# A change to a kernel

A Trainium2 kernel in raw Bass. Each change is traced through the code before it is run; then its result is given, and at the end why.

## The inputs

From the reference program:

~~~python
D_MODEL = 1024
BATCH = 1
SEQ = 256
DEPTH = 2
N_MIXERS = 2
N_POOL_LAYERS = (DEPTH + 1) // 2
N_ATTN_LAYERS = DEPTH // 2
POOL_WINDOWS = (2, 4, 8, 16)
N_POOL_GROUPS = len(POOL_WINDOWS)
POOL_GROUP_DIM = D_MODEL // N_POOL_GROUPS
HEAD_DIM = 64
N_Q_HEADS = D_MODEL // HEAD_DIM
N_KV_HEADS = 4
GQA_GROUP = N_Q_HEADS // N_KV_HEADS
WINDOW = 128
BLOCK = 128
ROPE_THETA = 500000.0
ROT_DIM = HEAD_DIM // 4
D_FF = 2816
LN_EPS = 1e-5
DEEPNORM_ALPHA = (2 * DEPTH) ** 0.25
DEEPNORM_BETA = (8 * DEPTH) ** -0.25
NEG_INF = -1e30
kernel_name = "hybrid_pool_swa_sink_macaron_deepnorm"
_drawn_inputs = setup_inputs
def setup_inputs(seed: int = 0) -> dict:
    key = jax.random.key(seed)
    ks = jax.random.split(key, 16)
    f32 = jnp.float32
    D, F = D_MODEL, D_FF
    QKV = (N_Q_HEADS + 2 * N_KV_HEADS) * HEAD_DIM
    x = jax.random.normal(ks[0], (BATCH, SEQ, D), f32)
    offs = jax.random.randint(ks[1], (BATCH, 1), 0, 1024, dtype=jnp.int32)
    positions = jnp.arange(SEQ, dtype=jnp.int32)[None, :] + offs
    ln_g = 1.0 + 0.02 * jax.random.normal(ks[2], (DEPTH, 3, D), f32)
    ln_b = 0.02 * jax.random.normal(ks[3], (DEPTH, 3, D), f32)
    ffn_w_gate = jax.random.normal(ks[4], (DEPTH, 2, D, F), f32) * D ** -0.5
    ffn_w_up = jax.random.normal(ks[5], (DEPTH, 2, D, F), f32) * D ** -0.5
    ffn_w_down = jax.random.normal(ks[6], (DEPTH, 2, F, D), f32) * (F ** -0.5 * DEEPNORM_BETA)
    pool_w = jax.random.normal(ks[7], (N_POOL_LAYERS, N_POOL_GROUPS, POOL_GROUP_DIM, POOL_GROUP_DIM), f32) * (POOL_GROUP_DIM ** -0.5 * DEEPNORM_BETA)
    pool_b = 0.01 * jax.random.normal(ks[8], (N_POOL_LAYERS, D), f32)
    pool_scale = 1.0 + 0.1 * jax.random.normal(ks[9], (N_POOL_LAYERS, D), f32)
    attn_w_qkv = jax.random.normal(ks[10], (N_ATTN_LAYERS, D, QKV), f32) * D ** -0.5
    attn_b_qkv = 0.01 * jax.random.normal(ks[11], (N_ATTN_LAYERS, QKV), f32)
    attn_sinks = 0.5 * jax.random.normal(ks[12], (N_ATTN_LAYERS, N_Q_HEADS), f32)
    attn_w_o = jax.random.normal(ks[13], (N_ATTN_LAYERS, N_Q_HEADS * HEAD_DIM, D), f32) * ((N_Q_HEADS * HEAD_DIM) ** -0.5 * DEEPNORM_BETA)
    attn_b_o = 0.01 * jax.random.normal(ks[14], (N_ATTN_LAYERS, D), f32)
    return {"x": x, "positions": positions, "ln_g": ln_g, "ln_b": ln_b,
            "ffn_w_gate": ffn_w_gate, "ffn_w_up": ffn_w_up, "ffn_w_down": ffn_w_down,
            "pool_w": pool_w, "pool_b": pool_b, "pool_scale": pool_scale,
            "attn_w_qkv": attn_w_qkv, "attn_b_qkv": attn_b_qkv, "attn_sinks": attn_sinks,
            "attn_w_o": attn_w_o, "attn_b_o": attn_b_o}
def setup_inputs(seed=0):
    import zlib
    import numpy as np
    out = dict(_drawn_inputs(seed))
    spreads = {}
    factors = {'pool_b': 8.0, 'attn_b_qkv': 8.0, 'attn_sinks': 8.0, 'attn_b_o': 8.0}
    for name, (base, spread) in spreads.items():
        noise = np.random.default_rng([zlib.crc32(name.encode()), seed]).standard_normal(out[name].shape)
        drawn = base * np.exp(spread * noise) if base else spread * noise
        out[name] = __import__('jax').numpy.asarray(drawn.astype(out[name].dtype))
    for name, factor in factors.items():
        out[name] = (out[name] * factor).astype(out[name].dtype)
    return out
~~~

## The kernel

This version passes the check below. Parts that the changes do not touch are left out, as marked.

~~~python
import math
from contextlib import ExitStack
import numpy as np
import concourse.bass as bass
from concourse import mybir
P = 128
D = 1024
S = 256
F = 2816
KT = D // P
TT = S // P
UNITS = F // P
# ... lines 13 to 23 left out
SCALE = HD ** -0.5
# ... lines 25 to 27 left out
POOL_UNITS = 2
WO_UNITS = 8
RAW_UNITS = 2
G0 = [0, UNITS, 2 * UNITS, 3 * UNITS + QKV_UNITS]
D0 = [0, UNITS + POOL_UNITS, 2 * UNITS + POOL_UNITS, 3 * UNITS + POOL_UNITS + WO_UNITS]
G_QKV = 3 * UNITS
D_POOL = UNITS
D_WO = 3 * UNITS + POOL_UNITS
# ... lines 36 to 38 left out
D_SLOTS = 4
T_EVENT = {1: 1, 2: 2, 3: 3, 4: 4}
FFN_NORM = [0, 2, 3, 5]
FFN_EVENT = [0, 1, 2, 4]
QKV_EVENT = 3
def trunk_kernel(nc, x, positions, ln_g, ln_b, w_gate, w_up, w_down, pool_w, pool_b, pool_scale,
# ... lines 45 to 51 left out
    with ExitStack() as ctx:
        def sb(name, shape, dt=f32):
            return ctx.enter_context(nc.sbuf_tensor(name, shape, dt))
        def sem(name):
            return ctx.enter_context(nc.semaphore(name))
        raw_g = sb("raw_g", [P, 2, 2, 2048])
        raw_d = sb("raw_d", [P, 2, 2, 1024])
# ... lines 59 to 62 left out
        xT_hi = sb("xT_hi", [P, KT, S], f32r)
        xT_lo = sb("xT_lo", [P, KT, S], f32r)
        hT_hi = sb("hT_hi", [P, D_SLOTS, S], f32r)
        hT_lo = sb("hT_lo", [P, D_SLOTS, S], f32r)
        xn = sb("xn", [P, TT, D])
        ax = sb("ax", [P, TT, D])
        xf = sb("xf", [P, TT, KT, P])
# ... lines 70 to 72 left out
        aux = sb("aux", [P, 2560])
        cst = sb("cst", [P, 4, P])
        lnT = sb("lnT", [P, 2, 6, KT])
        lnrow = ax[0:6 * KT, 1, 0:2 * P].rearrange("p (a c) -> p a c", a=2)
        stats = sb("stats", [P, 2, 6])
        mv = sb("mv", [P, 2, 2])
        rstd = sb("rstd", [P, 2, 2])
        mhalf = sb("mhalf", [P, 1])
        pos_i = sb("pos_i", [P, TT], i32)
        ang = sb("ang", [P, 8, TT, HALF])
        invf = sb("invf", [P, HALF])
        rot = sb("rot", [P, TT, 3, HALF])
        sinkb = sb("sinkb", [P, NQ])
        sm = sb("sm", [P, 2, 6, 4])
# ... lines 87 to 93 stand in the diff
        pT = [gb[:, i, :].rearrange("p (b h q) -> p b h q", b=2, h=4) for i in range(2)]
        ps = ctx.enter_context(nc.psum_tensor("ps", [P, 8, 512], f32))
        ACC = [[ps[:, 2 * t + h, :] for h in range(2)] for t in range(TT)]
        WORK = 4
        g_in = [sem("g_in0"), sem("g_in1")]
        d_in = [sem("d_in0"), sem("d_in1")]
        g_hi_done = sem("g_hi_done")
        g_lo_done = sem("g_lo_done")
        d_hi_done = sem("d_hi_done")
        d_lo_done = sem("d_lo_done")
        d_scaled = sem("d_scaled")
        g_used = sem("g_used")
        d_used = sem("d_used")
# ... lines 107 to 110 left out
        acc_done = sem("acc_done")
        stat_done = sem("stat_done")
        var_done = sem("var_done")
# ... lines 114 to 120 stand in the diff
        u_done = sem("u_done")
        u_hi_done = sem("u_hi_done")
        u_lo_done = sem("u_lo_done")
        axb_done = sem("axb_done")
        bs_done = sem("bs_done")
        x_in = [sem("x_in0"), sem("x_in1")]
# ... lines 127 to 129 left out
        aux_in = sem("aux_in")
# ... lines 131 to 133 left out
        lnT_done = sem("lnT_done")
# ... lines 135 to 158 left out
        def after(eng, s, value):
            if not isinstance(value, int) or value > 0:
                eng.wait_ge(s, value)
        def raw_unit(G, half):
            c = raw_g[:, (G // 2) % 2, half, :].rearrange("p (k f) -> p k f", k=KT)
            return c[:, :, (G % 2) * P:(G % 2 + 1) * P]
        def raw_qkv(G, half):
            return raw_g[:, (G // 2) % 2, G % 2, half * 1024:(half + 1) * 1024].rearrange("p (k f) -> p k f", k=KT)
        def g_half(buf, X, half):
# ... lines 168 to 178 stand in the diff
        @block.sync
        def _(sp):
            gate_v = w_gate.rearrange("l i (k p) f -> (l i) p k f", p=P)
# ... lines 182 to 186 left out
            def load_ffn(f, c, it):
                C, E = G0[f] // 2 + c, D0[f] // 2 + c
                if c == 2:
                    sp.wait_ge(g_used, G0[f] + RAW_UNITS)
# ... lines 191 to 198 left out
                for m in range(2):
                    sp.dma_start(raw_d[:, E % 2, m, :], down_v[f, :, bass.ds(2 * c + m + 4 * it, 1), :].rearrange("p a d -> p (a d)")).then_inc(d_in[E % 2], 16)
            def load_d(E, srcs):
                after(sp, d_lo_done, 2 * (E - 1))
                for m, src in enumerate(srcs):
                    dst = raw_d[:, E % 2, m, :]
                    sp.dma_start(dst.rearrange("p (g d) -> p g d", g=4) if len(src.shape) == 3 else dst, src).then_inc(d_in[E % 2], 16)
            sp.dma_start(cst[:, :, :], masks.rearrange("m p q -> p m q")).then_inc(cst_in, 16)
            for t in range(TT):
                sp.dma_start(xn[:, t, :], x[0, t * P:(t + 1) * P, :]).then_inc(x_in[t], 16)
            for f in range(FFNS):
# ... lines 210 to 216 left out
                if f == 2:
                    for i, j in enumerate((2, 0, 1)):
                        C = G_QKV // 2 + i
# ... lines 220 to 227 left out
            for t in range(TT):
                for h in range(2):
                    sp.wait_ge(y_done, 2 * t + h + 1)
                    sp.dma_start(out[0, t * P:(t + 1) * P, 512 * h:512 * (h + 1)], xn[:, t, 512 * h:512 * (h + 1)]).then_inc(out_done, 16)
            sp.wait_ge(out_done, 64)
        @block.gpsimd
        def _(gp):
            gp.dma_start(band[:, :, :], bands.rearrange("g p c -> p g c")).then_inc(band_in, 16)
            for j in range(HALF):
                gp.memset(invf[:, j:j + 1], float(np.float32(THETA) ** np.float32(-2.0 * j / ROT)))
            gp.memset(mhalf[:, :], -0.5).then_inc(consts, 1)
            gp.memset(kT[:, :, :, :], 0.0).then_inc(kz_done, 1)
            gp.dma_start(aux[:, 0:D], pool_scale[0:1, :].to_broadcast([P, D])).then_inc(aux_in, 16)
            gp.dma_start(aux[:, D:2 * D], pool_b[0:1, :].to_broadcast([P, D])).then_inc(aux_in, 16)
            gp.wait_ge(aux_in, 32)
            gp.tensor_tensor(aux[:, D:2 * D], aux[:, D:2 * D], aux[:, 0:D], ALU.mult).then_inc(bs_done, 1)
            for n in range(6):
                if n > 0:
                    gp.wait_ge(ax_done, 2 * n + 2)
                if n == 4:
# ... lines 248 to 266 stand in the diff
                if n == 3:
                    gp.wait_ge(aux_in, 64)
                    for t in range(TT):
                        gp.wait_ge(ax_done, 2 * (n + 1) + t + 1)
                        gp.tensor_tensor(ax[:, t, :], ax[:, t, :], aux[:, 1536:2560], ALU.add).then_inc(axb_done, 1)
        def attention_act(act, g_split, d_split):
            def wo_split(k):
                d_split(D_WO + k)
            def transposed(chunk):
                for t in range(TT):
                    act.wait_ge(qkT_ps, 2 * chunk + t + 1)
                    bank = ps[:, WORK + 2 + t, :].rearrange("p (a s) -> p a s", a=4)
                    if chunk == 0:
# ... lines 280 to 282 left out
                        act.activation(kT[HD:P, :, 1, t * P:(t + 1) * P], bank[HD:P], ACT.Copy).then_inc(qkT_done, 1)
                    else:
                        act.activation(qT[:, 4 * chunk - 4:4 * chunk, t * P:(t + 1) * P], bank, ACT.Copy).then_inc(qkT_done, 1)
            def diag(i):
                g, n = TASKS[i]
                if n == 1:
                    act.wait_ge(s_done, i + 1)
                    after(act, pT_ps, i - 1)
                    act.activation(sc[i % 2][:, :, :], two_banks[:, :, P:2 * P], ACT.Copy).then_inc(diag_done, 1)
            def exps(i):
                act.wait_ge(m_done, i + 1)
                for h in range(4):
                    act.activation(sc[i % 2][:, h, :], sc[i % 2][:, h, :], ACT.Exp, bias=sm[:, i % 2, 1, h:h + 1],
                                   scale=SCALE, accum_out=sm[:, i % 2, 3, h:h + 1])
                act.activation(sm[:, i % 2, 4, :], sm[:, i % 2, 2, :], ACT.Exp).then_inc(e_done, 1)
            def pT_copy(i):
                if TASKS[i][1] == 0:
                    act.wait_ge(pT_ps, i + 1)
                    act.activation(pT[i % 2][:, 1], ps[:, WORK + 2, :].rearrange("p (h q) -> p h q", h=4), ACT.Copy).then_inc(pT_a, 1)
            def o_hi(i):
                g, n = TASKS[i]
                act.wait_ge(oT_ps, i + 1)
                bank = ps[:, WORK + 3, :].rearrange("p (a e q) -> p a e q", a=2, e=2)
                act.activation(xT_hi[0:HD, 2 * g:2 * g + 2, n * P:(n + 1) * P], bank[0:HD, :, 0, :], ACT.Copy)
                act.activation(xT_hi[HD:P, 2 * g:2 * g + 2, n * P:(n + 1) * P], bank[HD:P, :, 1, :], ACT.Copy).then_inc(oT_hi_done, 1)
            act.wait_ge(qkv_sb, 1)
            act.activation(kd[:, :, :, 1, :], kd[:, :, :, 0, :], ACT.Copy)
            act.activation(vd[:, :, :, 1, :], vd[:, :, :, 0, :], ACT.Copy).then_inc(dup_done, 1)
# ... lines 311 to 321 left out
            for i in range(len(TASKS)):
# ... lines 323 to 326 left out
                pT_copy(i)
                if i + 1 < len(TASKS):
                    exps(i + 1)
# ... lines 330 to 337 stand in the diff
                X, G, src = split_unit(f, u)
                act.wait_ge(g_in[(G // 2) % 2], 32 * (G // 4 + 1) + 32 * it)
                after(act, g_used, (G0[f] + u - 3 if f is not None and u < 4 else G - 1) + 4 * it)
                for half in range(2):
                    act.activation(g_half(g_hi, X, half), src(G, half), ACT.Copy).then_inc(g_hi_done, 1)
            def d_split(E, it=0):
                act.wait_ge(d_in[(E // 2) % 2], 32 * (E // 4 + 1) + 32 * it)
                after(act, d_used, E - D_SLOTS + 1 + 4 * it)
                act.activation(d_hi[:, E % D_SLOTS, :], raw_d[:, (E // 2) % 2, E % 2, :], ACT.Copy).then_inc(d_hi_done, 1)
            def silu_of(f, u, it=0):
                act.wait_ge(g_used, G0[f] + u + 1 + 4 * it)
                act.activation(silu[:, u % 2, :], ps[:, WORK + u % 2, 0:S], ACT.Silu).then_inc(silu_done, 1)
            def h_hi_of(f, u, it=0):
                act.wait_ge(hf_done, UNITS * f + u + 1 + 4 * it)
# ... lines 352 to 404 stand in the diff
            turn, parts = 2.0 * math.pi, []
            for i in range(4):
                grid = 2.0 ** (9 + 11 * i)
                part = math.floor(turn * grid) / grid if i < 3 else float(np.float32(turn))
                parts.append(part)
# ... lines 410 to 412 left out
            link(dve.tensor_copy(ang[:, 7, :, 0], pos_i[:, :]))
# ... lines 414 to 431 left out
        def attention_dve(dve, link, note, g_split, d_split):
# ... lines 433 to 459 left out
            def scores(i):
                g, n = TASKS[i]
                s = sc[i % 2]
                if n == 0:
                    dve.wait_ge(s_done, i + 1)
                    after(dve, pT_ps, i - 1)
                    ins = dve.tensor_tensor(s[:, :, :], ps[:, WORK, :].rearrange("p (h j) -> p h j", h=4),
                                            cst[:, 1:2, :].to_broadcast([P, 4, P]), ALU.add)
                else:
                    dve.wait_ge(diag_done, g + 1)
                    ins = dve.copy_predicated(s[:, :, :], cst[:, 2:3, :].bitcast(i32).to_broadcast([P, 4, P]), two_banks[:, :, 0:P])
# ... lines 471 to 477 left out
                dve.tensor_scalar(st[:, 1, :], st[:, 5, :], -1.0, None, ALU.mult).then_inc(m_done, 1)
            def probabilities(i):
# ... lines 480 to 483 left out
                dve.tensor_tensor(sc[i % 2][:, :, :], sc[i % 2][:, :, :], st[:, 0, :].rearrange("p (h a) -> p h a", a=1).to_broadcast([P, 4, P]), ALU.mult).then_inc(p_done, 1)
            def pT_masked(i):
                if TASKS[i][1] == 1:
# ... lines 487 to 489 left out
                    dve.tensor_tensor(pT[i % 2][:, 0], src, prevT[:, :, :].to_broadcast([P, 4, P]), ALU.mult).then_inc(pT_v, 1)
            def o_lo(i):
                g, n = TASKS[i]
                dve.wait_ge(oT_hi_done, i + 1)
                bank = ps[:, WORK + 3, :].rearrange("p (a e q) -> p a e q", a=2, e=2)
# ... lines 495 to 498 left out
            dve.wait_ge(aux_in, 64)
# ... lines 500 to 509 left out
            d_split(D_WO + 3)
            scores(0)
            for i in range(len(TASKS)):
# ... lines 513 to 515 left out
                pT_masked(i)
                if i == 0:
                    chunk(2)
# ... lines 519 to 526 stand in the diff
            def note(ins):
                count[0] += 1
                ins.then_inc(order, 1)
                return count[0]
            def link(ins):
                dve.wait_ge(order, note(ins))
            def g_split(f, u, it=0):
                X, G, src = split_unit(f, u)
                for half in range(2):
                    dve.wait_ge(g_hi_done, 2 * X + half + 1 + 8 * it)
                    dve.tensor_tensor(g_half(g_lo, X, half), src(G, half), g_half(g_hi, X, half).bitcast(f32), ALU.subtract).then_inc(g_lo_done, 1)
            def d_split(E, it=0):
                dve.wait_ge(d_hi_done, E + 1 + 4 * it)
                dve.tensor_tensor(d_lo[:, E % D_SLOTS, :], raw_d[:, (E // 2) % 2, E % 2, :], d_hi[:, E % D_SLOTS, :].bitcast(f32), ALU.subtract).then_inc(d_lo_done, 1)
            def h_of(f, u, it=0):
                dve.wait_ge(silu_done, UNITS * f + u + 1 + 4 * it)
                dve.tensor_tensor(hf[:, u % 2, :], silu[:, u % 2, :], ps[:, WORK + u % 2, S:2 * S], ALU.mult).then_inc(hf_done, 1)
            def h_lo_of(f, u, it=0):
                dve.wait_ge(h_hi_done, UNITS * f + u + 1 + 4 * it)
                slot = (D0[f] + u) % D_SLOTS
# ... lines 547 to 584 stand in the diff
                    at = slice(4 * q, 4 * q + 4), slice(t * P, (t + 1) * P)
                    dve.tensor_tensor(xT_lo[:, at[0], at[1]], xf[:, t, at[0], :], xT_hi[:, at[0], at[1]].bitcast(f32),
                                      ALU.subtract).then_inc(x_lo_done, 1)
# ... lines 588 to 596 stand in the diff
            dve.tensor_copy(lnT[:, :, :, :].rearrange("p a n k -> p (a n k)"), ps[:, 7, 0:96]).then_inc(lnT_done, 1)
            for t in range(TT):
                channel_major(0, t)
# ... lines 600 to 692 stand in the diff
                        k, E = 2 * g + j, D_POOL + j
                        if t == 0:
                            pe.wait_ge(u_lo_done, g + 1)
                            if g == 0:
                                pe.wait_ge(d_lo_done, E + 1)
                        tok = slice(t * P, (t + 1) * P)
# ... lines 699 to 705 stand in the diff
            def qkv(c, half, t, used=False):
                X = X_QKV + 2 * c + half
                bank = ps[:, (2 * c + t) % 4, :]
# ... lines 709 to 715 left out
                for j in range(4):
                    w_hi, w_lo = (b[:, X % G_SLOTS, 512 * j:512 * (j + 1)] for b in (g_hi, g_lo))
                    k = 4 * half + j
                    x_hi, x_lo = xT_hi[:, k, tok], xT_lo[:, k, tok]
                    ins = pe.matmul(bank, x_hi, w_hi, start=k == 0, stop=False)
                    if j == 0 and used:
                        ins.then_inc(g_used, 1)
                    pe.matmul(bank, x_hi, w_lo, start=False, stop=False)
                    last = pe.matmul(bank, x_lo, w_hi, start=False, stop=k == KT - 1)
                return last
# ... lines 726 to 732 stand in the diff
                if c == 2:
                    pe.wait_ge(oT_lo_done, 1)
                for t in range(TT):
                    for j in range(4):
                        src = kd[:, t, j, :, :].rearrange("p e d -> p (e d)") if c == 0 else xn[:, t, 512 * (c - 1) + P * j:512 * (c - 1) + P * (j + 1)]
                        last = pe.transpose(ps[:, WORK + 2 + t, P * j:P * (j + 1)], src, ident)
                    last.then_inc(qkT_ps, 1)
            def scores(i):
                g, n = TASKS[i]
                if i == 0:
                    pe.wait_ge(qkT_done, 4)
                    pe.wait_ge(hf_done, 3 * UNITS)
# ... lines 745 to 760 left out
            def values(i):
                g, n = TASKS[i]
                pe.wait_ge(pT_a if n == 0 else pT_v, g + 1)
                after(pe, oT_lo_done, i)
                o = ps[:, WORK + 3, :]
                own = pT[i % 2][:, 1].rearrange("p h q -> p (h q)")
                prev = pT[i % 2][:, 0].rearrange("p h q -> p (h q)")
                v = [vd[:, t, g, :, :].rearrange("p e d -> p (e d)") for t in range(TT)]
# ... lines 769 to 786 stand in the diff
            qkv(0, 1, 0).then_inc(qkv_done, 1)
            qkv(0, 0, 1).then_inc(g_used, 1)
            qkv(0, 1, 1).then_inc(qkv_done, 1)
# ... lines 790 to 801 left out
            for i in range(len(TASKS)):
# ... lines 803 to 808 left out
                probs_T(i)
                if i >= 2:
# ... lines 811 to 819 stand in the diff
            def three(out_, l_hi, l_lo, r_hi, r_lo, start, stop):
                pe.matmul(out_, l_hi, r_hi, start=start, stop=False)
                pe.matmul(out_, l_hi, r_lo, start=False, stop=False)
                return pe.matmul(out_, l_lo, r_hi, start=False, stop=stop)
            def gate_up_raw(f, u, t):
                e, G = FFN_EVENT[f], G0[f] + u
                if u == 0 and t == 0:
                    pe.wait_ge(g_in[(G // 2) % 2], 32 * (G // 4 + 1))
# ... lines 828 to 834 stand in the diff
                    last.then_inc(g_used, 1)
            def gate_up(f, u, it=0):
                X = X0[f] + u
                pe.wait_ge(g_lo_done, 2 * X + 2 + 8 * it)
                pe.wait_ge(hf_done, UNITS * f + u - 1 + 4 * it)
                for m in range(2):
                    for k in range(KT):
                        if u == RAW_UNITS and m == 0 and k == 0:
                            pe.wait_ge(x_lo_done, 4 * FFN_EVENT[f] + 4)
                        w_hi, w_lo = g_half(g_hi, X, m)[:, k, :], g_half(g_lo, X, m)[:, k, :]
                        last = three(ps[:, WORK + u % 2, m * S:(m + 1) * S], w_hi, w_lo,
                                     xT_hi[:, k, :], xT_lo[:, k, :], k == 0, k == KT - 1)
                last.then_inc(g_used, 1)
            def down(E, l_hi, l_lo, ts, first, final, it=0):
                if ts[0] == 0:
                    pe.wait_ge(d_lo_done, E + 1 + 4 * it)
                for t in ts:
                    for h in range(2):
# ... lines 853 to 874 stand in the diff
                            last.then_inc(d_used, used)
                    last.then_inc(tr_done, 1)
            pe.wait_ge(cst_in, 16)
            pe.wait_ge(small_in, 64)
            for a in range(2):
                last = pe.transpose(ps[:, 7, 48 * a:48 * (a + 1)], lnrow[:, a, :], ident[0:48, 0:48])
            last.then_inc(lnT_ps, 1)
            pe.wait_ge(lnT_done, 1)
            for f in range(FFNS):
# ... lines 884 to 891 left out
                with pe.Fori(0, (UNITS - 6) // 4) as it:
                    for u in range(2, 6):
                        gate_up(f, u, it)
                        ffn_down(f, u - 1, it=it)
                last_u = UNITS - 4
                gate_up(f, last_u)
                ffn_down(f, last_u - 1)
                gate_up(f, last_u + 1)
                ffn_down(f, last_u, (0,))
                gate_up(f, last_u + 2)
                ffn_down(f, last_u + 1, (0,))
# ... lines 903 to 912 stand in the diff
                    attention_pe(pe, three, down, transposes)
_INS = ["x", "positions", "ln_g", "ln_b", "ffn_w_gate", "ffn_w_up", "ffn_w_down", "pool_w", "pool_b", "pool_scale",
        "attn_w_qkv", "attn_b_qkv", "attn_sinks", "attn_w_o", "attn_b_o"]
def pool_bands():
    full = np.zeros((4, S, S), np.float64)
    for g, win in enumerate(WINDOWS):
        for s in range(S):
            lo = max(s + 1 - win, 0)
# ... lines 921 to 927 stand in the diff
    return np.stack([eye, (j > q) * NEG, j > q, j >= q]).astype(np.float32)
def kernel(**inputs):
# ... lines 930 to 934 left out
    for name, a in named:
        a = np.ascontiguousarray(a)
        arrays[f"in_{name}"] = a
        args.append(nc.dram_tensor(f"in_{name}", a.shape, mybir.dt.from_np(a.dtype), kind="ExternalInput").ap())
    args.append(nc.dram_tensor("out_y", (1, S, D), mybir.dt.float32, kind="ExternalOutput").ap())
# ... lines 940 to 942 left out
~~~

## The check

Each version is built for the chip and then run in the instruction-level simulator with its race detector on. The run must end, and the outputs must be finite and agree with the reference within bounds. A version can fail by a data race, a semaphore race, a deadlock, NaN or inf, wrong values, a read of memory that it has not written, or a refusal by the build. The simulator fills memory that was never written with NaN and refuses most reads of bytes that still belong to an earlier tile. The race detector takes semaphore waits and drains, with what follows from them, as order. Queue order serves between TensorE's matmuls and transposes, except in the row-tile case below; on another engine it does not order a compute instruction's write after an earlier compute instruction's read, whatever the distance. It also counts as data races, when nothing orders them, two engines on one PSUM bank and 32-partition quadrant, reads included; two matmuls from different row tiles of one tiling mode into one bank and quadrant; and two Pool instructions in which different Q7 cores both read or both write the same 16 partitions, the cores being counted from each operand's start partition. A wait on an engine's compute instruction covers its earlier compute instructions. Most reads of SBUF or PSUM bytes last written under another tensor's name are refused, padding included.

## Change 1, to the kernel above

~~~diff
--- before.py
+++ after.py
@@ -87,7 +87,7 @@
         vd = sb("vd", [P, TT, NKV, 2, HD])
         qT = sb("qT", [P, KT, S])
         kT = sb("kT", [P, NKV, 2, S])
-        band = qT[:, :, :].rearrange("p k s -> p (k s)")[:, 0:4 * 272].rearrange("p (g c) -> p g c", g=4)
+        band = qT[:, :, :].rearrange("p k s -> p (k s)")[:, 0:4 * 384].rearrange("p (g c) -> p g c", g=4)
         kd = xf[:, 0].rearrange("p k s -> p (k s)").rearrange("p (t g e d) -> p t g e d", t=TT, g=NKV, e=2)
         sc = [silu[:, :, :].rearrange("p a s -> p (a s)").rearrange("p (h j) -> p h j", h=4),
               hf[:, :, :].rearrange("p a s -> p (a s)").rearrange("p (h j) -> p h j", h=4)]
@@ -114,7 +114,8 @@
         rstd_done = sem("rstd_done")
         xn_done = sem("xn_done")
         tr_done = sem("tr_done")
-        xf_done = sem("xf_done")
+        xf_lo_done = sem("xf_lo_done")
+        xf_up_done = sem("xf_up_done")
         x_hi_done = sem("x_hi_done")
         x_lo_done = sem("x_lo_done")
         ax_done = sem("ax_done")
@@ -168,11 +169,8 @@
             return buf[:, X % G_SLOTS, half * 1024:(half + 1) * 1024].rearrange("p (k f) -> p k f", k=KT)
         def split_unit(f, u):
             return (X_QKV + u, G_QKV + u, raw_qkv) if f is None else (X0[f] + u, G0[f] + u, raw_unit)
-        def ahead(f, u):
-            if u + 2 < UNITS:
-                return f, u + 2
-            return None if f == 3 else (None, u + 2 - UNITS) if f == 2 else (f + 1, u + 2 - UNITS + RAW_UNITS)
         two_banks = ps[:, WORK:WORK + 2, :].rearrange("p b (h j) -> p (b h) j", h=2)
+        axb = xf[:, :, :, :].rearrange("p t k s -> p t (k s)")
         rtmp = xf[:, 1, 0:2, :].rearrange("p a (h j) -> p a h j", h=8)
         prevT = xf[:, 1, 2:3, :]
         block = ctx.enter_context(nc.Block())
@@ -248,19 +246,23 @@
                     gp.wait_ge(oT_ps, len(TASKS))
                 gp.dma_start(gb[:, 0, :], ln_g[n // 3, n % 3:n % 3 + 1, :].to_broadcast([P, D])).then_inc(gb_in, 16)
                 gp.dma_start(gb[:, 1, :], ln_b[n // 3, n % 3:n % 3 + 1, :].to_broadcast([P, D])).then_inc(gb_in, 16)
+                if n == 0:
+                    for k in range(POOL_UNITS):
+                        raw = raw_d[:, (D_POOL // 2) % 2, k, :]
+                        if k == 0:
+                            gp.wait_ge(d_in[(D_POOL // 2) % 2], 32 * (D_POOL // 4 + 1))
+                        gp.tensor_tensor(raw, raw, aux[:, 0:D], ALU.mult).then_inc(d_scaled, 1)
+                    gp.wait_ge(bs_done, 1)
                 for t in range(TT):
                     gp.wait_ge(stat_done, 2 * n + t + 1)
                     gp.tensor_scalar(rstd[:, t, 0:1], mv[:, t, 1:2], EPS, None, ALU.add).then_inc(var_done, 1)
                     gp.wait_ge(var_done, 2 * n + t + 1)
                     gp.tensor_tensor(rstd[:, t, 1:2], rstd[:, t, 0:1], mhalf[:, :], ALU.pow).then_inc(rstd_done, 1)
                 if n == 0:
-                    gp.wait_ge(bs_done, 1)
-                    gp.wait_ge(u_done, KT // 2)
                     for t in range(TT):
                         gp.wait_ge(ax_done, 2 * (n + 1) + t + 1)
-                        gp.tensor_tensor(ax[:, t, :], ax[:, t, :], aux[:, D:2 * D], ALU.add).then_inc(axb_done, 1)
+                        gp.tensor_tensor(axb[:, t, :], ax[:, t, :], aux[:, D:2 * D], ALU.add).then_inc(axb_done, 1)
                 if n == 1:
-                    gp.wait_ge(d_scaled, 2)
                     gp.wait_ge(axb_done, 2)
                     gp.dma_start(aux[:, 0:1536], b_qkv[0:1, :].to_broadcast([P, 1536])).then_inc(aux_in, 16)
                     gp.dma_start(aux[:, 1536:2560], b_o[0:1, :].to_broadcast([P, D])).then_inc(aux_in, 16)
@@ -330,8 +332,6 @@
                 o_hi(i)
                 if i >= 4:
                     wo_split(i)
-            for u in range(RAW_UNITS, RAW_UNITS + 2):
-                g_split(3, u)
         @block.scalar
         def _(act):
             def g_split(f, u, it=0):
@@ -352,53 +352,69 @@
                 act.activation(hT_hi[:, (D0[f] + u) % D_SLOTS, :], hf[:, u % 2, :], ACT.Copy).then_inc(h_hi_done, 1)
             def unit(f, u, it=0):
                 silu_of(f, u, it)
-                late = u + 2 >= UNITS
-                if late:
-                    h_hi_of(f, u, it)
-                if u >= RAW_UNITS and ahead(f, u):
-                    g_split(*ahead(f, u), it)
-                if not late:
-                    h_hi_of(f, u, it)
-                    d_split(D0[f] + u + 2, it)
-            def x_hi(e):
+                if 1 <= u < UNITS - 2:
+                    g_split(f, u + 2, it)
+                h_hi_of(f, u, it)
+                if u + 1 < UNITS:
+                    d_split(D0[f] + u + 1, it)
+            def channel_major(e):
                 for t in range(TT):
-                    for q in range(2):
-                        act.wait_ge(xf_done, 4 * e + 2 * t + q + 1)
-                        act.activation(xT_hi[:, 4 * q:4 * q + 4, t * P:(t + 1) * P], xf[:, t, 4 * q:4 * q + 4, :], ACT.Copy).then_inc(x_hi_done, 1)
+                    act.wait_ge(tr_done, 4 * e + 2 * t + 2)
+                    bank = ps[:, WORK + 3, :].rearrange("p (k s) -> p k s", k=4)
+                    if e == 0:
+                        last = act.activation(xf[:, t, 4:8, :], bank, ACT.Copy)
+                    else:
+                        for k in range(4, 8):
+                            last = act.activation(xf[:, t, k, :], bank[:, k - 4, :], ACT.Identity, bias=lnT[:, 1, e, k:k + 1],
+                                                  scale=lnT[:, 0, e, k:k + 1])
+                    last.then_inc(xf_up_done, 1)
+                    if e == QKV_EVENT:
+                        x_hi(e, t)
+                if e == QKV_EVENT:
+                    g_split(None, 1)
+                else:
+                    for t in range(TT):
+                        x_hi(e, t)
+            def x_hi(e, t):
+                for q, ready in enumerate((xf_lo_done, xf_up_done)):
+                    act.wait_ge(ready, 2 * e + t + 1)
+                    act.activation(xT_hi[:, 4 * q:4 * q + 4, t * P:(t + 1) * P], xf[:, t, 4 * q:4 * q + 4, :], ACT.Copy).then_inc(x_hi_done, 1)
             act.dma_start(lnrow[:, 0, :], ln_g.rearrange("l n (k p) -> (l n k) p", p=P)).then_inc(small_in, 16)
             act.dma_start(lnrow[:, 1, :], ln_b.rearrange("l n (k p) -> (l n k) p", p=P)).then_inc(small_in, 16)
             act.dma_start(pos_i[:, :], positions[0].rearrange("(t p) -> p t", p=P), allow_slow_non_contiguous=True).then_inc(small_in, 16)
             act.dma_start(sinkb[:, :], sinks[0:1, :].to_broadcast([P, NQ])).then_inc(small_in, 16)
-            x_hi(0)
+            act.wait_ge(lnT_done, 1)
+            channel_major(0)
             act.wait_ge(ang_done, 1)
             act.activation(rot[:, :, 1, :], ang[:, 0], ACT.Sin)
             act.activation(rot[:, :, 0, :], ang[:, 1], ACT.Sin).then_inc(sin_done, 1)
-            for u in range(RAW_UNITS, RAW_UNITS + 2):
-                g_split(0, u)
+            g_split(0, RAW_UNITS)
             for f in range(FFNS):
-                for u in range(2):
-                    d_split(D0[f] + u)
-                for u in range(4):
+                d_split(D0[f])
+                for u in range(5):
                     unit(f, u)
                 with act.Fori(0, (UNITS - 6) // 4) as it:
-                    for u in range(4, 8):
+                    for u in range(5, 9):
                         unit(f, u, it)
-                for u in range(UNITS - 2, UNITS):
-                    unit(f, u)
+                unit(f, UNITS - 1)
                 if f == 0:
+                    for k in range(POOL_UNITS):
+                        act.wait_ge(d_scaled, k + 1)
+                        d_split(D_POOL + k)
                     for c in range(KT // 2):
                         act.wait_ge(u_done, c + 1)
                         act.activation(xT_hi[:, 2 * c:2 * c + 2, :], ps[:, WORK + c, :].rearrange("p (a s) -> p a s", a=2), ACT.Copy).then_inc(u_hi_done, 1)
-                    for k in range(POOL_UNITS):
-                        act.wait_ge(d_scaled, k + 1)
-                        d_split(D_POOL + k)
-                    x_hi(1)
+                    channel_major(1)
+                    g_split(1, RAW_UNITS)
                 if f == 1:
-                    x_hi(2)
+                    channel_major(2)
+                    g_split(2, RAW_UNITS)
                 if f == 2:
-                    x_hi(QKV_EVENT)
+                    g_split(None, 0)
+                    channel_major(QKV_EVENT)
                     attention_act(act, g_split, d_split)
-                    x_hi(4)
+                    channel_major(4)
+                    g_split(3, RAW_UNITS)
         def rotary_tables(dve, link):
             dve.wait_ge(small_in, 64)
             dve.wait_ge(consts, 1)
@@ -519,8 +535,6 @@
                 o_lo(i)
                 if i >= 4:
                     d_split(D_WO + i)
-            for u in range(RAW_UNITS, RAW_UNITS + 2):
-                g_split(3, u)
         @block.vector
         def _(dve):
             count = [0]
@@ -547,38 +561,40 @@
                 dve.tensor_tensor(hT_lo[:, slot, :], hf[:, u % 2, :], hT_hi[:, slot, :].bitcast(f32), ALU.subtract).then_inc(h_lo_done, 1)
             def unit(f, u, it=0):
                 h_of(f, u, it)
-                late = u + 2 >= UNITS
-                if late:
-                    h_lo_of(f, u, it)
-                if u >= RAW_UNITS and ahead(f, u):
-                    g_split(*ahead(f, u), it)
-                if not late:
-                    h_lo_of(f, u, it)
-                    d_split(D0[f] + u + 2, it)
-            def normalise(n, t, coef):
-                dve.wait_ge(acc_done, 2 * n + t + 1)
-                at = [note(dve.scalar_tensor_tensor(xn[:, t, 512 * h:512 * (h + 1)], ACC[t][h], coef,
-                                                    ax[:, t, 512 * h:512 * (h + 1)], ALU.mult, ALU.add)) for h in range(2)]
+                if 1 <= u < UNITS - 2:
+                    g_split(f, u + 2, it)
+                h_lo_of(f, u, it)
+                if u + 1 < UNITS:
+                    d_split(D0[f] + u + 1, it)
+                if f > 0 and u in (2, 3):
+                    residual(FFN_EVENT[f], u - 2)
+            def normalise(n, t, coef, filler=None, res=ax):
+                halves = [slice(512 * h, 512 * (h + 1)) for h in range(2)]
+                at = []
                 for h in range(2):
+                    dve.wait_ge(acc_done, 4 * n + 2 * t + h + 1)
+                    at.append(note(dve.scalar_tensor_tensor(xn[:, t, halves[h]], ACC[t][h], coef, res[:, t, halves[h]], ALU.mult, ALU.add)))
                     dve.wait_ge(order, at[h])
-                    last = dve.bn_stats(stats[:, h, :], xn[:, t, 512 * h:512 * (h + 1)])
+                    last = dve.bn_stats(stats[:, h, :], xn[:, t, halves[h]])
                     if h == 0:
                         note(last)
                 link(last)
                 dve.bn_aggr(mv[:, t, :], stats[:, :, :].rearrange("p a b -> p (a b)")).then_inc(stat_done, 1)
+                if filler:
+                    filler(t)
                 dve.wait_ge(rstd_done, 2 * n + t + 1)
-                dve.tensor_scalar(xn[:, t, :], xn[:, t, :], mv[:, t, 0:1], rstd[:, t, 1:2], ALU.subtract, ALU.mult).then_inc(xn_done, 1)
+                for h in range(2):
+                    dve.tensor_scalar(xn[:, t, halves[h]], xn[:, t, halves[h]], mv[:, t, 0:1], rstd[:, t, 1:2],
+                                      ALU.subtract, ALU.mult).then_inc(xn_done, 1)
             def channel_major(e, t):
-                for q in range(2):
-                    dve.wait_ge(tr_done, 4 * e + 2 * t + q + 1)
-                    bank = ps[:, WORK + 2 + q, :].rearrange("p (k s) -> p k s", k=4)
-                    if e == 0:
-                        last = dve.tensor_copy(xf[:, t, 4 * q:4 * q + 4, :], bank)
-                    else:
-                        for k in range(4):
-                            last = dve.tensor_scalar(xf[:, t, 4 * q + k, :], bank[:, k, :], lnT[:, 0, e, 4 * q + k:4 * q + k + 1],
-                                                     lnT[:, 1, e, 4 * q + k:4 * q + k + 1], ALU.mult, ALU.add)
-                    last.then_inc(xf_done, 1)
+                dve.wait_ge(tr_done, 4 * e + 2 * t + 1)
+                bank = ps[:, WORK + 2, :].rearrange("p (k s) -> p k s", k=4)
+                if e == 0:
+                    last = dve.tensor_copy(xf[:, t, 0:4, :], bank)
+                else:
+                    for k in range(4):
+                        last = dve.tensor_scalar(xf[:, t, k, :], bank[:, k, :], lnT[:, 0, e, k:k + 1], lnT[:, 1, e, k:k + 1], ALU.mult, ALU.add)
+                last.then_inc(xf_lo_done, 1)
             def x_lo(e, t):
                 for q in range(2):
                     dve.wait_ge(x_hi_done, 4 * e + 2 * t + q + 1)
@@ -588,9 +604,7 @@
             def residual(n, t):
                 if t == 0:
                     dve.wait_ge(gb_in, 32 * (n + 1))
-                    dve.wait_ge(xn_done, 2 * n + 1)
-                if t == 1:
-                    dve.wait_ge(xn_done, 2 * n + 2)
+                dve.wait_ge(xn_done, 4 * n + 2 * t + 2)
                 link(dve.scalar_tensor_tensor(ax[:, t, :], xn[:, t, :], ALPHA, gb[:, 0, :], ALU.mult, ALU.mult))
                 dve.scalar_tensor_tensor(ax[:, t, :], gb[:, 1, :], ALPHA, ax[:, t, :], ALU.mult, ALU.add).then_inc(ax_done, 1)
             dve.wait_ge(lnT_ps, 1)
@@ -600,93 +614,83 @@
             for t in range(TT):
                 x_lo(0, t)
             rotary_tables(dve, link)
-            for u in range(RAW_UNITS, RAW_UNITS + 2):
-                g_split(0, u)
+            g_split(0, RAW_UNITS)
             for t in range(TT):
                 dve.tensor_scalar(ax[:, t, :], xn[:, t, :], ALPHA, None, ALU.mult).then_inc(ax_done, 1)
             for f in range(FFNS):
-                for u in range(2):
-                    d_split(D0[f] + u)
-                for u in range(4):
+                d_split(D0[f])
+                for u in range(5):
                     unit(f, u)
                 with dve.Fori(0, (UNITS - 6) // 4) as it:
-                    for u in range(4, 8):
+                    for u in range(5, 9):
                         unit(f, u, it)
-                for u in range(UNITS - 2, UNITS):
-                    unit(f, u)
-                n = FFN_NORM[f]
+                unit(f, UNITS - 1)
                 if f == 0:
                     for t in range(TT):
-                        normalise(0, t, 0.5)
+                        normalise(0, t, 0.5, filler=lambda t: d_split(D_POOL + t))
                         residual(0, t)
-                    dve.wait_ge(aux_in, 32)
-                    for k in range(POOL_UNITS):
-                        E = D_POOL + k
-                        if k == 0:
-                            dve.wait_ge(d_in[(E // 2) % 2], 32 * (E // 4 + 1))
-                        dve.tensor_tensor(raw_d[:, (E // 2) % 2, E % 2, :], raw_d[:, (E // 2) % 2, E % 2, :], aux[:, 0:D], ALU.mult).then_inc(d_scaled, 1)
                     for c in range(KT // 2):
                         dve.wait_ge(u_hi_done, c + 1)
                         dve.tensor_tensor(xT_lo[:, 2 * c:2 * c + 2, :], ps[:, WORK + c, :].rearrange("p (a s) -> p a s", a=2),
                                           xT_hi[:, 2 * c:2 * c + 2, :].bitcast(f32), ALU.subtract).then_inc(u_lo_done, 1)
-                    for k in range(POOL_UNITS):
-                        d_split(D_POOL + k)
-                    dve.wait_ge(axb_done, 2)
-                    for t in range(TT):
-                        normalise(1, t, 1.0)
+                    for t in range(TT):
+                        dve.wait_ge(axb_done, t + 1)
+                        normalise(1, t, 1.0, res=axb)
                         channel_major(1, t)
                     for t in range(TT):
                         x_lo(1, t)
-                    for t in range(TT):
-                        residual(1, t)
-                elif f < 3:
-                    for t in range(TT):
-                        normalise(n, t, 0.5)
-                        channel_major(f + 1, t)
-                        if f == 2:
-                            x_lo(f + 1, t)
-                    if f != 2:
-                        for t in range(TT):
-                            x_lo(f + 1, t)
-                    for t in range(TT):
-                        residual(n, t)
-                    if f == 2:
-                        attention_dve(dve, link, note, g_split, d_split)
-                        dve.wait_ge(axb_done, 4)
-                        for t in range(TT):
-                            normalise(4, t, 1.0)
-                            channel_major(4, t)
-                        for t in range(TT):
-                            x_lo(4, t)
-                        for t in range(TT):
-                            residual(4, t)
+                    g_split(1, RAW_UNITS)
+                elif f == 1:
+                    for t in range(TT):
+                        normalise(2, t, 0.5)
+                        channel_major(2, t)
+                    for t in range(TT):
+                        x_lo(2, t)
+                    g_split(2, RAW_UNITS)
+                elif f == 2:
+                    for t in range(TT):
+                        normalise(3, t, 0.5, filler=lambda t: g_split(None, 0) if t == 0 else None)
+                        channel_major(QKV_EVENT, t)
+                        x_lo(QKV_EVENT, t)
+                    g_split(None, 1)
+                    for t in range(TT):
+                        residual(3, t)
+                    attention_dve(dve, link, note, g_split, d_split)
+                    for t in range(TT):
+                        dve.wait_ge(axb_done, TT + t + 1)
+                        normalise(4, t, 1.0)
+                        channel_major(4, t)
+                    for t in range(TT):
+                        x_lo(4, t)
+                    g_split(3, RAW_UNITS)
                 else:
                     for t in range(TT):
                         normalise(5, t, 0.5)
                         if t == 0:
                             dve.wait_ge(gb_in, 32 * 6)
-                        dve.wait_ge(xn_done, 10 + t + 1)
                         for h in range(2):
+                            dve.wait_ge(xn_done, 4 * 5 + 2 * t + h + 1)
                             y = xn[:, t, 512 * h:512 * (h + 1)]
                             link(dve.tensor_tensor(y, y, gb[:, 0, 512 * h:512 * (h + 1)], ALU.mult))
                             dve.tensor_tensor(y, y, gb[:, 1, 512 * h:512 * (h + 1)], ALU.add).then_inc(y_done, 1)
         def pool_pe(pe, three):
             pe.wait_ge(band_in, 16)
             pe.wait_ge(hf_done, UNITS)
-            for c in range(KT // 2):
-                for k in (2 * c, 2 * c + 1):
-                    b = band[:, k // 2, :]
-                    o = ps[:, WORK + c, (k % 2) * S:(k % 2 + 1) * S]
-                    if k == 0:
-                        pe.wait_ge(ax_done, 3)
-                    ins = pe.matmul(o[:, 0:P], ax[:, 0, k * P:(k + 1) * P], b[:, 0:P], start=True, stop=True)
-                    if k == 0:
-                        ins.then_inc(d_used, 1)
-                    if k == 0:
-                        pe.wait_ge(ax_done, 4)
-                    pe.matmul(o[:, P:2 * P], ax[:, 1, k * P:(k + 1) * P], b[:, P:2 * P], start=True, stop=False)
-                    last = pe.matmul(o[:, P:P + 16], ax[:, 0, k * P:(k + 1) * P], b[:, 2 * P:2 * P + 16], start=False, stop=True)
-                last.then_inc(u_done, 1)
+            for t in range(TT):
+                for c in range(KT // 2):
+                    for k in (2 * c, 2 * c + 1):
+                        b = band[:, k // 2, :]
+                        o = ps[:, WORK + c, (k % 2) * S:(k % 2 + 1) * S]
+                        if k == 0:
+                            pe.wait_ge(ax_done, 3 + t)
+                        if t == 0:
+                            last = pe.matmul(o, ax[:, 0, k * P:(k + 1) * P], b[:, 0:S], start=k % 2 == 0, stop=False)
+                            if k == 0:
+                                last.then_inc(d_used, 1)
+                        else:
+                            last = pe.matmul(o[:, P:S], ax[:, 1, k * P:(k + 1) * P], b[:, S:S + P], start=False, stop=k % 2 == 1)
+                    if t == 1:
+                        last.then_inc(u_done, 1)
             for t in range(TT):
                 for g in range(len(WINDOWS)):
                     for j in range(2):
@@ -699,7 +703,8 @@
                         w_hi, w_lo = (b[:, E % D_SLOTS, g * GC:(g + 1) * GC] for b in (d_hi, d_lo))
                         last = three(ACC[t][g // 2][:, (g % 2) * GC:(g % 2 + 1) * GC], xT_hi[:, k, tok], xT_lo[:, k, tok],
                                      w_hi, w_lo, j == 0, j == 1)
-                last.then_inc(acc_done, 1)
+                    if g % 2 == 1:
+                        last.then_inc(acc_done, 1)
         def attention_pe(pe, three, down, transposes):
             ident = cst[:, 0, :]
             e = QKV_EVENT
@@ -726,7 +731,8 @@
             def to_channels(c):
                 if c == 0:
                     pe.wait_ge(dup_done, 1)
-                    pe.wait_ge(xf_done, 4 * e + 4)
+                    pe.wait_ge(xf_lo_done, 2 * e + 2)
+                    pe.wait_ge(xf_up_done, 2 * e + 2)
                 else:
                     pe.wait_ge(qkv_sb, c + 1)
                     pe.wait_ge(qkT_done, 2 * c)
@@ -769,18 +775,14 @@
                 if n == 1:
                     pe.matmul(o, v[0], prev, start=True, stop=False)
                 pe.matmul(o, v[n], own, start=n == 0, stop=True).then_inc(oT_ps, 1)
-            def wo(k, ts=(0, 1), norm=False):
+            def wo(k, ts=(0, 1)):
                 if ts[0] == 0:
                     pe.wait_ge(oT_lo_done, 2 * (k // 2) + (2 if ts[-1] == 1 else 1))
                     if k == 0:
                         pe.wait_ge(qkv_sb, 3)
                 else:
                     pe.wait_ge(oT_lo_done, 2 * (k // 2) + 2)
-                last = down(D_WO + k, xT_hi[:, k, :], xT_lo[:, k, :], ts, k == 0, k == WO_UNITS - 1)
-                if norm:
-                    last.then_inc(acc_done, 1)
-                elif ts[-1] == 1:
-                    last.then_inc(d_used, 1)
+                down(D_WO + k, xT_hi[:, k, :], xT_lo[:, k, :], ts, k == 0, k == WO_UNITS - 1)
             transposes(e, 0, used=1)
             qkv(0, 0, 0)
             transposes(e, 1)
@@ -811,9 +813,9 @@
                     wo(i - 2)
                 values(i)
             wo(6, (0,))
-            wo(7, (0,), norm=True)
+            wo(7, (0,))
             wo(6, (1,))
-            wo(7, (1,), norm=True)
+            wo(7, (1,))
         @block.tensor
         def _(pe):
             ident = cst[:, 0, :]
@@ -828,7 +830,7 @@
                 for m in range(2):
                     for k in range(KT):
                         if m == 0 and k % 4 == 0:
-                            pe.wait_ge(xf_done, 4 * e + 2 * t + k // 4 + 1)
+                            pe.wait_ge((xf_lo_done, xf_up_done)[k // 4], 2 * e + t + 1)
                         last = pe.matmul(ps[:, WORK + u % 2, m * S + t * P:m * S + (t + 1) * P], raw_unit(G, m)[:, k, :],
                                          xf[:, t, k, :], start=k == 0, stop=k == KT - 1)
                 if t == TT - 1:
@@ -853,22 +855,20 @@
                         w_hi, w_lo = (b[:, E % D_SLOTS, 512 * h:512 * (h + 1)] for b in (d_hi, d_lo))
                         tok = slice(t * P, (t + 1) * P)
                         last = three(ACC[t][h], l_hi[:, tok], l_lo[:, tok], w_hi, w_lo, first, final)
-                return last
-            def ffn_down(f, u, ts=(0, 1), it=0, norm=None):
+                        if final:
+                            last.then_inc(acc_done, 1)
+                if not final and ts[-1] == TT - 1:
+                    last.then_inc(d_used, 1)
+            def ffn_down(f, u, ts=(0, 1), it=0):
                 if ts[0] == 0:
                     pe.wait_ge(h_lo_done, UNITS * f + u + 1 + 4 * it)
                 E = D0[f] + u
-                final = u == UNITS - 1 and norm is not None
-                last = down(E, hT_hi[:, E % D_SLOTS, :], hT_lo[:, E % D_SLOTS, :], ts, u == 0, final, it)
-                if final:
-                    last.then_inc(acc_done, 1)
-                elif ts[-1] == TT - 1:
-                    last.then_inc(d_used, 1)
+                final = u == UNITS - 1
+                down(E, hT_hi[:, E % D_SLOTS, :], hT_lo[:, E % D_SLOTS, :], ts, u == 0, final, it)
             def transposes(e, t, used=0):
                 for q in range(2):
-                    if q == 0:
-                        pe.wait_ge(*((xn_done, 2 * e + t + 1) if e > 0 else (x_in[t], 16)))
-                    after(pe, xf_done, 4 * e + 2 * t + q - 1)
+                    pe.wait_ge(*((xn_done, 4 * e + 2 * t + q + 1) if e > 0 else (x_in[t], 16)))
+                    after(pe, (xf_lo_done, xf_up_done)[q], 2 * e + t)
                     for k in range(4 * q, 4 * q + 4):
                         last = pe.transpose(ps[:, WORK + 2 + q, (k % 4) * P:(k % 4 + 1) * P], xn[:, t, k * P:(k + 1) * P], ident)
                         if k == 0 and used:
@@ -903,10 +903,10 @@
                 gate_up(f, last_u + 3)
                 ffn_down(f, last_u + 2, (0,))
                 ffn_down(f, last_u, (1,))
-                ffn_down(f, last_u + 3, (0,), norm=FFN_NORM[f])
+                ffn_down(f, last_u + 3, (0,))
                 ffn_down(f, last_u + 1, (1,))
                 ffn_down(f, last_u + 2, (1,))
-                ffn_down(f, last_u + 3, (1,), norm=FFN_NORM[f])
+                ffn_down(f, last_u + 3, (1,))
                 if f == 0:
                     pool_pe(pe, three)
                 if f == 2:
@@ -921,7 +921,7 @@
             full[g, lo:s + 1, s] = 1.0 / (s + 1 - lo)
             full[g, s, s] -= 1.0
     full /= ALPHA
-    return np.concatenate([full[:, :P, :P], full[:, P:, P:], full[:, :P, P:P + 16]], axis=2).astype(np.float32)
+    return np.concatenate([full[:, :P, :], full[:, P:, P:]], axis=2).astype(np.float32)
 def attention_masks():
     q, j = np.arange(P)[:, None], np.arange(P)[None, :]
     eye = (q == j)
~~~

### Trace

1. Hunks in order.
- `band`: view of `qT` widened from 4*272 to 4*384.
- Semaphores: `xf_done` becomes `xf_lo_done` and `xf_up_done`.
- `ahead` goes; `axb`, a view of all `xf`, arrives.
- Pool engine: scales raw_d for the pool weights (`d_scaled`), writes `axb` instead of `ax`, waits reordered.
- `attention_act` and `attention_dve`: the tail `g_split(3, ...)` goes.
- ACT: `unit` splits u+2 for g and u+1 for d; `channel_major` is new (bank 7); peel is 0..4, loop body 5..8, tail UNITS-1.
- DVE: same `unit` schedule, `residual` inside units 2 and 3, `normalise` with per-half waits, filler and `res`, `channel_major` on bank 6 only.
- `pool_pe`: t outermost, start/stop by k parity, banks 4..7; `acc_done` per half.
- `to_channels`, `wo`, `gate_up_raw`, `down`, `ffn_down`, `transposes`: new counts.
- `pool_bands`: 256+128 columns.

2. Band. The view needs 1536 of the 2048 elements in a partition of `qT`. `np.concatenate([full[:, :P, :], full[:, P:, P:]], axis=2)` has 384 columns. `b[:, 0:S]` holds token block 0 as source and `b[:, S:S + P]` block 1 onto outputs P..S. The shape and meaning agree.

3. Pool accumulation. Does `start=k % 2 == 0` spoil the neighbour? For k=0, t=0 the bank 4 bits are cleared and columns 0:256 written. For k=1, `start=False` meets clear bits in columns 256:512 and overwrites. At t=1 both add to columns P:S with their bits set. The Trainium skill, under PSUM, gives exactly this: `first_mm` clears the whole bank, and a later write without it overwrites where the bit is clear. No second start touches the bank, so the sums are right.

4. `axb` in `xf`. The Pool engine writes `xf[:, t]` after ax_done 3+t, which follows acc_done of event 0, hence after all raw matmuls. DVE reads after `dve.wait_ge(axb_done, t + 1)`. Both reads are waited through `order`, so writing `xf[:, t, 0:4]` later is ordered. ACT's upper write follows tr_done, which follows xn_done. The place closes.

5. Pool scaling. D_POOL=22: the wait is `d_in[1]` at 32*6=192, six odd pairs (1..11). `load_d` for pair 11 needs d_lo_done 20. DVE reaches 22 by unit 20 without anything that the Pool engine does after this wait, so the new dependency of rstd on this load makes no cycle in the printed lines. The exact place of that load on the sync queue is left out.

6. acc_done and xn_done. `down` gives one increment per (t, h) at the final unit, 4 per norm; pool gives one at g=1 and g=3 per t, also 4. The waits `4 * n + 2 * t + h + 1` fit. xn_done gives 2 per t; `transposes` waits 4e+2t+q+1 and `residual` 4n+2t+2. These agree. d_used remains absent on finals, as `if not final` says.

7. Residuals. f=1 does event 1, f=2 event 2, f=3 event 4, with event 3 explicit. ax_done reaches 6, 8, 10, 12 as the Pool engine's `ax_done` waits need. gb for n=4 arrives after oT_ps, before residual(4). No cycle.

8. The unit loop. The loop runs (22-6)//4 = 4 trips; PE's own loop, u=2..5 followed by last_u=18, confirms four. ACT and DVE now cover 0..4 peeled, then 5..8, 9..12, 13..16, 17..20, then 21. The unit coverage is right.

9. Which g splits come out of it? `if 1 <= u < UNITS - 2: g_split(f, u + 2, it)` tests the Python u, 5..8, not u+4*it. Peel: u=1..4 gives 3..6. Trip it=0 gives 7..10. Trip it=3 has arguments 7..10, that is units 19, 20, 21 and 22. With `g_split(f, 2)` before, this is 21 splits, while an FFN has units 2..21 to split, 20 of them. Can a bound exclude the last? At u=8, it=3 the test is 1 <= 8 < 20, true. No other guard exists. `d_split` at the same point gives unit 21, which is valid.

10. What the extra split does at f=0. G=10, wait `g_in[1]` at 32*3+96=192, pair 11, the first gate/up chunk of FFN 1. The removed schedule waited for G=24, pair 12, in FFN 0's unit 20, and pair 11 is the earlier chunk; the load lines are left out. g_used must reach 10-1+12=21, which PE gives after gate_up(20). DVE waits `g_hi_done` at 2*(X0[0]+22)+half+1, met by ACT's extra split. So the extra trip can go through, leaving g_hi_done and g_lo_done two higher.

11. Do later counts absorb it? X0 is left out, but `dve.wait_ge(g_hi_done, 2 * X + half + 1 + 8 * it)` makes X the number of splits before. Before the change, `ahead(0, 20)` returned (1, 2) straight after unit 21 was split, so X0[1]+2 equals X0[0]+22. The extra split therefore uses the X of `g_split(1, RAW_UNITS)`.

12. Then DVE's `g_split(1, RAW_UNITS)` waits for 2X+1 and 2X+2, values already reached. ACT's copy for unit 2 of FFN 1 writes `g_half(g_hi, X, half)` after its x_hi(1, 1). DVE's latest other wait on ACT is x_hi_done for event 1, signalled before that copy. DVE's subtraction reads g_hi of slot X with nothing ordering it after ACT's write. That is a read/write pair between two engines, unordered on every schedule. PE has the same defect: gate_up(1, 2) waits g_lo_done 2X+2, already met, and reads g_hi and g_lo while both engines may write them.

13. Further on, each FFN adds another extra split. At f=3, G0[3]=66+6=72, and argument 10 gives G=82: wait `g_in[1]` at 32*21+96=768. Pairs run 0..46, 23 of them odd, at most 736. ACT would never pass it, so a hang stands behind the race.

14. Weighing. The pool, norm and `axb` changes hold. The extra trip of `g_split` in the loop's last unit is certain from the printed bound. Its first effect is the unordered g_hi access between FFN 0 and FFN 1, met well before the FFN 3 hang; wrong weights would follow as well. Forecast: a data race on g_hi/g_lo, with the deadlock as the second candidate.

Verdict before the run: it fails with a data race (chance of passing: 4 in 100).

### Result

The version failed with a data race.

~~~text
RaceCondition: Single-core race (core 0)
READ(raw_g) without proper synchronization with prior op WRITE(raw_g) that updates g_in0 to 208, but this READ only waited on g_in0 >= 192. The prior op is SDMA packets on HWDGE queue of SP (qSPDynamicHW) engines 0,1,2,3,4,5,6,7,8,9,10,11,12,13,14,15 (#53 on engine 0).
Prior Instruction I-142 :  SP DMACopy wait:S[g_lo_done]>=40 out=[dt.float32@raw_g_set:[[8192, 128], [256, 8], [1, 256]]] in=[dt.float32@in_ffn_w_gate_set+2883840:[[2816, 128], [360448, 8], [1, 256]]] queue=qSPDynamicHW mode=Copy oob_is_err=True cce_op=AluOpType.bypass single_packet=False ant_dge_precooked=True  update:S[g_in0]+=16
Current Instruction I-1625 : DVE TensorTensor wait:S[g_hi_done]>=41 out=[dt.float32r@g_lo_set:[[4096, 128], [1, 1024]]] in=[dt.float32@raw_g_set:[[8192, 128], [256, 8], [1, 128]], dt.float32@g_hi_set:[[4096, 128], [1, 1024]]] op=AluOpType.subtract  update:S[g_lo_done]++1
~~~

## Trying a fix

Steps 9 to 12 found it: in FFN 0, loop unit 8 at `it` 3 splits a unit 22. That raises `g_hi_done` past 41, so `g_split(1, RAW_UNITS)` reads pair 12 of `raw_g`, whose I-142 write brings `g_in0` to 208, knowing only 192.

~~~diff
--- before.py
+++ after.py
@@ -394,8 +394,9 @@
                 for u in range(5):
                     unit(f, u)
-                with act.Fori(0, (UNITS - 6) // 4) as it:
+                with act.Fori(0, (UNITS - 6) // 4 - 1) as it:
                     for u in range(5, 9):
                         unit(f, u, it)
-                unit(f, UNITS - 1)
+                for u in range(UNITS - 5, UNITS):
+                    unit(f, u)
                 if f == 0:
                     for k in range(POOL_UNITS):
@@ -622,8 +623,9 @@
                 for u in range(5):
                     unit(f, u)
-                with dve.Fori(0, (UNITS - 6) // 4) as it:
+                with dve.Fori(0, (UNITS - 6) // 4 - 1) as it:
                     for u in range(5, 9):
                         unit(f, u, it)
-                unit(f, UNITS - 1)
+                for u in range(UNITS - 5, UNITS):
+                    unit(f, u)
                 if f == 0:
                     for t in range(TT):
~~~

Three trips cover units 5 to 16, and the tail covers 17 to 21 with plain numbers. The guard now stops splits after unit 21, giving 20 per FFN on both engines, so `g_split(1, RAW_UNITS)` waits for its own copy. The wait counts and slots of units 17 to 21 equal the old trip's. The main risk is a second fault in the attention or normalisation changes, hidden by the first and partly resting on lines left out. Chance of passing: 82 in 100.

The patched version passed the check.

The pass confirms that the four-trip loop's extra split was the fault, and shows no second one in the simulator; the patched version was not run on a chip. It cures the fault: the guard sees units 19 and 20 themselves, and no wait is added. It gives up no part of the change; it only unrolls one loop trip per FFN on ACT and DVE. Neither hunk was run alone. The forecast's "the old trip's" fits units 17 to 20; unit 21 already stood after the loop.

## Why change 1 failed

The deciding rule is that a wait met by another increment than the one meant orders only what comes before that other increment. Here `g_hi_done` reached 41 and 42 by the copy of unit 22, which says nothing of unit 2's load or copy. Before the change, each engine made exactly one split per value of X. `ahead` gave the loop units u=4..7 only the splits of 6 to 21, and the peeled units 20 and 21 took the first two splits of the next FFN, those of QKV at `f == 2` and none at `f == 3`, so each 2X+1 stood for its own copy.

A chip would be harmed. The Trainium skill's DMA page says that only the full count means that the data has landed.

The trace in hindsight. The forecast was right, and steps 9 to 12 decided it: 21 splits against 20, then the early-met 2X+1.

Step 12 is false in "PE has the same defect: gate_up(1, 2)". That matmul also waits `hf_done` >= 22+2-1=23. The increment to 23 comes from `h_of(1, 0)`, after DVE's `g_split(1, 2)` and, through `silu_done`, after ACT's. At `gate_up(1, 3)` the 44 is met before DVE splits unit 3, but `ffn_down(1, 1)` ahead of it waits `h_lo_done` >= 24, which comes from `h_lo_of(1, 1)`, after that split.

Step 12 names `g_hi`. The message names `raw_g`, the other operand of the same DVE instruction, which the trace did not see. Step 13's hang rests on the printed counts and was not run. The patched version splits no unit 22, so neither fault remains in it. Step 11 inferred X0 from removed lines, and the printed 41 confirms X=20.

To carry over. When a peeled software loop is re-split, evaluate guards that test the Python index at the last trip's real unit, and count the increments per engine. One extra split lets later cumulative waits pass early.
